# A change to a kernel

A Trainium2 kernel in raw Bass. Each change is traced through the code before it is run; then its result is given, and at the end why.

## The inputs

From the reference program:

~~~python
D_MODEL = 1024
BATCH = 1
SEQ = 512
DEPTH = 2
CHUNK = 64
Q_BLOCK = 128
N_HEADS = 4
HEAD_DIM = 128
BRANCH_W = N_HEADS * HEAD_DIM
RET_DK = HEAD_DIM
RET_DV = HEAD_DIM
GLA_DK = HEAD_DIM // 2
GLA_DV = HEAD_DIM
GLA_LOWRANK = 16
GLA_TAU = 16.0
FOX_D = HEAD_DIM
N_BRANCH = 3
D_FF = 2816
CONV_W = 3
ROPE_BASE = 10000.0
EPS = 1e-6
IN_SPLITS = (
    N_HEADS * RET_DK, N_HEADS * RET_DK, N_HEADS * RET_DV, N_HEADS * RET_DV,
    N_HEADS * GLA_DK, N_HEADS * GLA_DK, N_HEADS * GLA_DV, GLA_LOWRANK, N_HEADS * GLA_DV,
    N_HEADS * FOX_D, N_HEADS * FOX_D, N_HEADS * FOX_D, N_HEADS,
)
IN_W = sum(IN_SPLITS)
F32 = jnp.float32
N_MIXERS = 2
POOL_WINDOWS = (2, 4, 8, 16)
N_POOL_GROUPS = len(POOL_WINDOWS)
POOL_GROUP_DIM = D_MODEL // N_POOL_GROUPS
HEAD_DIM_2 = 64
N_HEADS_2 = D_MODEL // HEAD_DIM_2
D_ATTN = N_HEADS_2 * HEAD_DIM_2
ATTN_PATTERNS = ((128, 1), (512, 4), (2048, 16))
N_ATTN_GROUPS = len(ATTN_PATTERNS)
ROPE_THETA = 10000.0
NEG_INF = -1e30
def setup_inputs(seed=0):
    out = dict(first_inputs(seed))
    for name, value in second_inputs(seed + 1).items():
        if name != "x":
            out[name + "_2"] = value
    return out
def setup_inputs(seed=0):
    import zlib
    import numpy as np
    out = dict(_drawn_inputs(seed))
    spreads = {}
    factors = {'norm1_g': 4.917,
     'norm2_g': 5.738,
     'b_gla_a': 6.53,
     'b_fox_f': 6.911,
     'ret_norm_g': 8.0,
     'gla_norm_g': 8.0,
     'q_norm_g': 8.0,
     'k_norm_g': 8.0,
     'b_mg': 8.0,
     'b_conv': 8.0,
     'norm_mix_2': 8.0,
     'norm_ffn_2': 8.0,
     'pool_scale_2': 8.0,
     'attn_w_qkv_2': 3.392,
     'attn_w_out_2': 3.322}
    for name, (base, spread) in spreads.items():
        noise = np.random.default_rng([zlib.crc32(name.encode()), seed]).standard_normal(out[name].shape)
        drawn = base * np.exp(spread * noise) if base else spread * noise
        out[name] = jnp.asarray(drawn.astype(out[name].dtype))
    for name, factor in factors.items():
        out[name] = (out[name] * factor).astype(out[name].dtype)
    return out
~~~

## The kernel

This version passes the check below. Parts that the changes do not touch are left out, as marked.

~~~python
from contextlib import ExitStack
from itertools import chain
import concourse.bass as bass
import numpy as np
from concourse import mybir
F32 = mybir.dt.float32
F32R = mybir.dt.float32r
ALU = mybir.AluOpType
ACT = mybir.ActivationFunctionType
AXX = mybir.AxisListType.X
S = 512
D = 1024
# ... lines 13 to 24 left out
CON = [("ident", 128), ("tail", 128), ("window", 256), ("dil", 128), ("chunk", 2),
# ... lines 26 to 32 left out
def tables():
    i = np.arange(128)
    out = {}
    out["ident"] = np.eye(128)
# ... lines 37 to 61 left out
    out["con"] = np.concatenate([out.pop(name) for name, _ in CON], axis=1)
# ... lines 63 to 71 left out
def bc(col, n):
    return col.to_broadcast([col.shape[0], n])
# ... lines 74 to 104 left out
    def up(self, *keys):
        self.n += self.step
        for key in keys:
            key = key if isinstance(key, tuple) else (key,)
            if self.sure:
                assert self.table[key] == self.n, (self.sem, key)
            else:
                assert key not in self.table, key
            self.table[key] = self.n
        return self.sem, self.step
    def at(self, *key):
        if self.sure:
            return self.sem, self.table[key]
        return self.sem, 1
# ... lines 119 to 123 left out
    def wait_ge(self, *waits):
        for w in waits:
            if w is None:
                continue
            sem, value = w
            if self.met.get(id(sem), 0) < value:
                self.met[id(sem)] = value
                self.e.wait_ge(sem, value)
# ... lines 132 to 136 left out
class Marks:
    def __init__(self, sem):
        self.const = Mark(sem("const_set"))
        self.dense = Mark(sem("dense_product"))
        self.attn = Mark(sem("attention_product"))
        self.stat = Mark(sem("statistic_product"))
        self.hi = Mark(sem("weight_hi"))
        self.lo = Mark(sem("weight_lo"))
        self.room = Mark(sem("fox_room_cleared"))
# ... lines 146 to 148 left out
        self.vtake = Mark(sem("dve_evicted"))
        self.vattn = Mark(sem("dve_attention"))
        self.vnorm = Mark(sem("dve_norm"))
# ... lines 152 to 155 left out
        self.con = Mark(sem("constants_loaded"), 16)
# ... lines 157 to 164 left out
    def all(self):
        return [self.const, self.dense, self.attn, self.stat, self.hi, self.lo, self.room, self.atake, self.aattn,
                self.anorm, self.vtake, self.vattn, self.vnorm, *self.ring, self.ring_b, self.ring_c, *self.par,
                self.con, *self.x_in, *self.ada_in, self.cos, self.sin, self.decay, self.wa, self.ba, *self.stored]
class Kernel:
    def __init__(self, I, T, out, marks, raw, t, bank):
        self.I, self.T, self.out, self.m, self.raw, self.t, self.bank = I, T, out, marks, raw, t, bank
# ... lines 172 to 186 left out
        self.e, self.q, self.K, self.m, self.t, self.bank, self.I = e, Waits(e), K, K.m, K.t, K.bank, K.I
# ... lines 188 to 286 left out
class TensorSteps(Steps):
    def __init__(self, e, K):
        super().__init__(e, K)
        self.free = {b: None for b in K.bank}
# ... lines 291 to 305 left out
    def dot(self, out, terms, keys, waits=(), start=True, stop=True):
        e, q, m = self.e, self.q, self.m
        last = len(terms) - 1
        for k, (wh, wl, xh, xl, ready) in enumerate(terms):
# ... lines 310 to 313 left out
            if k == last:
                mm.then_inc(*m.dense.up(*keys))
# ... lines 316 to 326 left out
        self.free[b] = freed()
# ... lines 328 to 330 left out
    def projects(self, jobs, nid):
# ... lines 332 to 339 left out
        for hf in range(2 if nid else 0):
            c = halves_of(hf)
            for k in range(8):
                if hf == 0 and k in ((0, 3, 5) if self.half_left else (3, 5)):
                    next(self.norm)
                for n, key, b, (hi, lo), freed in first:
# ... lines 346 to 350 left out
                    if hf == 1 and k == 7:
                        mm.then_inc(*m.dense.up(key, ("chunk", n)))
# ... lines 353 to 382 left out
    def head_rows(self, parts, ready, keys):
        e, q, ident = self.e, self.q, self.t["ident"]
        q.wait_ge(*ready, *[self.free[b] for b, _, _ in parts])
        for j in range(4):
            for b, r, row in parts:
                c = 32 * r + j
                r = slice(32 * r, 32 * r + 32)
                mm = e.matmul(self.bank[b][:, j * 128:j * 128 + 128], bc(ident[r, c:c + 1], 128), row[r, :], start=True,
                              stop=True)
        mm.then_inc(*self.m.stat.up(*keys))
    def spread(self, cols, b, ready, key, n=4):
        e, q = self.e, self.q
        q.wait_ge(ready, self.free[b])
        for r in range(n):
            mm = e.transpose(self.bank[b][:, r * 128:r * 128 + 128], bc(cols[:, r:r + 1], 128), self.t["ident"][:, :])
# ... lines 398 to 409 left out
        self.free[b] = m.anorm.at("sd", nid, hf)
# ... lines 411 to 421 left out
    def startup(self):
        e, q, m, t = self.e, self.q, self.m, self.t
        q.wait_ge(m.const.at("eps"))
        for j, n in ((4, 56), (0, 117), (1, 66), (2, 117), (3, 66)):
            b = ("s0", "s1")[j % 2]
            q.wait_ge(self.free[b], *[p.at(0) for p in m.par], m.con.at(0))
            e.transpose(self.bank[b][:, 0:n], t["PST"][0:n, j, :], t["ident"][0:n, 0:n]).then_inc(*m.stat.up(("par", j)))
# ... lines 429 to 434 left out
    def ada_row(self, i, b, gs=range(4)):
# ... lines 436 to 438 left out
        for g in gs:
            n = 4 * i + g
            q.wait_ge(m.ada_in[n].at(1))
            for k in range(2):
                kk = 2 * g + k
                r = 32 * (kk % 4)
                mm = e.matmul(out[r:r + 32, :], bc(t["CA"][:, kk:kk + 1], 32), t["ada"][:, n % ADA_ROOM, k * 512:k * 512 + 512],
# ... lines 446 to 458 left out
        self.free[b] = m.vnorm.at("mod", 0, i)
# ... lines 460 to 479 left out
    def first_tiles(self, first):
        e, q, m, t = self.e, self.q, self.m, self.t
        for k in range(8):
            for i, (n, key, b, (hi, lo), freed) in enumerate(first):
# ... lines 484 to 488 left out
                if k == 7:
                    mm.then_inc(*m.dense.up(key, ("chunk", n)))
# ... lines 491 to 518 left out
        self.free[b] = m.vnorm.at("mod", l, q_)
    def turn_x(self, ks):
        e, q, m, t = self.e, self.q, self.m, self.t
        for k in ks:
# ... lines 523 to 525 left out
            for r in range(4):
                mm = e.transpose(self.bank[b][:, r * 128:r * 128 + 128], t["XS"][:, r, k * 128:k * 128 + 128],
                                 t["ident"][:, :])
# ... lines 529 to 544 left out
        e, q, m, t, bank, free = self.e, self.q, self.m, self.t, self.bank, self.free
# ... lines 546 to 580 left out
    def fox_inputs(self, l):
        m, t, bank = self.m, self.t, self.bank
# ... lines 583 to 587 left out
        n = self.chunk(parts, 1024, tag=("small", l))
        yield from self.tile_of(n, ("small", l), lambda: m.vtake.at("small", l))
# ... lines 590 to 609 left out
        self.free["b2"] = m.aattn.at("fsd", l, k)
    def fox_norm(self, l):
        m, t = self.m, self.t
        for h in range(4):
            if h % 2 == 0:
                parts = []
                for i in (h, 4 + h, 1 + h, 5 + h):
                    b = HEAD_BANKS[2 * (i % 2) + i // 4]
                    parts.append((b, (i % 4 + i // 4 * 2) % 4, t["foxR"][:, i // 4, :]))
                self.head_rows(parts, [m.vattn.at("fr", l, 0), m.vattn.at("fr", l, 1)],
                               [("fspread", l, i) for i in (h, 4 + h, 1 + h, 5 + h)])
                for i in (h, 4 + h, 1 + h, 5 + h):
                    self.free[HEAD_BANKS[2 * (i % 2) + i // 4]] = m.vattn.at("fn", l, i)
            yield None
    def fox_attention(self, l):
# ... lines 625 to 632 stand in the diff
            h, i = steps[n]
            b = f"s{n % 2}"
            w = 128 * (i + 1)
            o = bank[b]
            q.wait_ge(m.vattn.at("fn", l, h), m.vattn.at("fn", l, 4 + h), free[b], m.anorm.at("causalR"))
            e.matmul(o[:, 0:w], t["fq"][:, h, i * 128:w], t["fk"][:, h, 0:w], start=True, stop=False)
            e.matmul(o[:, i * 128:w], t["identR"][:, :], t["causalR"][:, :], start=False,
                     stop=True).then_inc(*m.attn.up(("fs", l, n)))
            free[b] = m.vattn.at("fm", l, n)
        def turn(n):
            h, i = steps[n]
            b = f"t{n % 2}"
            q.wait_ge(m.vattn.at("fp", l, n), free[b])
            for j in range(i + 1):
                mm = e.transpose(bank[b][:, j * 128:j * 128 + 128], t["foxP"][:, n % 3, j * 128:j * 128 + 128],
                                 t["ident"][:, :])
# ... lines 649 to 680 left out
    def gla_gates(self, l):
        e, q, m, t, bank, free = self.e, self.q, self.m, self.t, self.bank, self.free
        for u in range(2):
            o = bank[f"s{u}"]
            q.wait_ge(m.vtake.at("glr", l), m.wa.at(l), m.ba.at(l), free[f"s{u}"])
# ... lines 686 to 694 left out
        e, q, m, t, bank, free = self.e, self.q, self.m, self.t, self.bank, self.free
# ... lines 696 to 786 left out
        I, m = self.I, self.m
# ... lines 788 to 796 left out
    def out_proj(self, name, i, norm):
# ... lines 798 to 811 left out
        if kt == 8:
# ... lines 813 to 815 left out
            for i, k in enumerate(rows):
                for d, n, k0, kn, hi, lo, b in first:
# ... lines 818 to 822 left out
                    if i == 7:
                        mm.then_inc(*m.dense.up(("out", nid, d, "w"), ("chunk", n)))
# ... lines 825 to 850 left out
        I, m = self.I, self.m
# ... lines 852 to 860 left out
        I, m = self.I, self.m
# ... lines 862 to 874 left out
        I, m, t = self.I, self.m, self.t
# ... lines 876 to 892 left out
    def attn_inputs(self):
# ... lines 894 to 898 left out
        def turn_values():
            for p in turned:
                b = self.take_bank(("avr", p))
                q.wait_ge(m.atake.at("avt", p), self.free[b])
                for n in range(4):
                    c = slice(n * 128, n * 128 + 128)
                    mm = e.transpose(self.bank[b][:, c], t["aV"][:, c], t["ident"][:, :])
# ... lines 906 to 942 left out
        e, q, m, t, bank, free = self.e, self.q, self.m, self.t, self.bank, self.free
# ... lines 944 to 953 left out
    def attn_turn(self, s):
        e, q, m, t, bank, free = self.e, self.q, self.m, self.t, self.bank, self.free
# ... lines 956 to 958 left out
        for hh in range(2):
            for j in range(nt):
                c = 128 * (hh * nt + j)
                mm = e.transpose(bank[b][:, c:c + 128], t["aP"][:, s % 3, hh, j * 128:j * 128 + 128], t["ident"][:, :])
        mm.then_inc(*m.attn.up(("at", s)))
        free[b] = m.aattn.at("at", s)
    def attn_value(self, s):
        e, q, m, t, bank, free = self.e, self.q, self.m, self.t, self.bank, self.free
# ... lines 967 to 984 left out
    def attn_order(self):
        e, q, m, t, bank, free = self.e, self.q, self.m, self.t, self.bank, self.free
        V = t["aG"]
        q.wait_ge(m.vattn.at("msum", 0), free["t1"])
        for n in range(4):
            for r in range(4):
                mm = e.matmul(bank["t1"][32 * n:32 * n + 32, r:r + 5:4], t["ident"][:, r:128:4], V[:, n:n + 5:4],
# ... lines 992 to 995 left out
        m, free = self.m, self.free
# ... lines 997 to 1001 left out
    def finish(self):
        e, q, m, t, bank, free = self.e, self.q, self.m, self.t, self.bank, self.free
        def turn(r, u):
# ... lines 1005 to 1007 left out
            for k in range(4 * u, 4 * u + 4):
                q.wait_ge(m.vnorm.at("y", 1) if r >= 2 and k == 7 else m.anorm.at("y", k, part_of(8, k, r // 2)))
                mm = e.transpose(bank[b][:, (k % 4) * 128:(k % 4) * 128 + 128], t["X"][:, k, r * 128:r * 128 + 128],
                                 t["ident"][:, :])
# ... lines 1012 to 1028 left out
class ScalarSteps(Steps):
# ... lines 1030 to 1123 left out
    def startup(self):
# ... lines 1125 to 1129 left out
        q.wait_ge(m.con.at(0))
        e.activation(t["identR"][:, :], t["ident"], ACT.Copy).then_inc(*m.anorm.up(("identR",)))
# ... lines 1132 to 1167 left out
    def rope(self, key, half, scale, tmp, kept, after=None):
        e, q, m = self.e, self.q, self.m
        out = self.bank[self.K.where.get(key, "b0")]
        q.wait_ge(m.dense.at(*key), kept, after)
# ... lines 1172 to 1196 left out
        e, q, m, t, bank = self.e, self.q, self.m, self.t, self.bank
# ... lines 1198 to 1208 left out
    def fox_inputs(self, l):
        e, q, m, t = self.e, self.q, self.m, self.t
        yield from self.tile()
        FFR, FFT = t["FFR"], t["FFT"]
        z = slice(96, 100)
        q.wait_ge(m.vtake.at("small", l))
        e.activation(FFT[z, :], FFR[z, :], ACT.Abs).then_inc(*m.atake.up(("fabs", l)))
        q.wait_ge(m.atake.at("fabs", l))
        e.activation(FFT[z, :], FFT[z, :], ACT.Exp, scale=-1.0).then_inc(*m.atake.up(("fexp", l)))
        q.wait_ge(m.atake.at("fexp", l))
        e.activation(FFT[z, :], FFT[z, :], ACT.Ln, bias=t["one"][z, 0:1]).then_inc(*m.atake.up(("fln", l)))
        for i in range(8):
# ... lines 1221 to 1224 left out
            q.wait_ge(m.dense.at(*key))
            e.activation(t[("fqS", "fkS")[i // 4]][:, i % 4, :], self.bank[self.K.where.get(key, "b0")][:, :],
                         ACT.Square).then_inc(*m.atake.up(("fsq", l, i)))
        for c in range(2):
            def take(u, c=c):
                key = ("fv", l, c, u)
                q.wait_ge(m.dense.at(*key), m.stat.at("fsum", l, 1))
# ... lines 1232 to 1242 left out
        e, q, m, t, bank = self.e, self.q, self.m, self.t, self.bank
# ... lines 1244 to 1276 left out
    def gla_inputs(self, l):
        e, q, m, t = self.e, self.q, self.m, self.t
        def keep_k(u):
            key = ("gk", l, u)
            q.wait_ge(m.dense.at(*key))
# ... lines 1282 to 1285 left out
        for c in range(2):
            def keep_v(u, c=c):
                key = ("gv", l, c, u)
                q.wait_ge(m.dense.at(*key))
# ... lines 1290 to 1293 left out
        for c in range(2):
            key = ("gq", l, c)
            yield from self.tile()
            q.wait_ge(m.dense.at(*key))
# ... lines 1298 to 1300 left out
        e, q, m, t, bank = self.e, self.q, self.m, self.t, self.bank
# ... lines 1302 to 1335 left out
    def gated(self, l, which):
# ... lines 1337 to 1339 left out
        for h in range(4):
            key = ("gate", l, which, h)
            yield from self.tile()
            q.wait_ge(m.dense.at(*key), m.vtake.at("gated", l, which - 1, h) if which else None)
# ... lines 1344 to 1346 left out
    def mixing(self, l, dp, branches):
        e, q, m, t = self.e, self.q, self.m, self.t
        c = pcol(l, "b_mg")
        for n in branches:
            for u in range(2):
# ... lines 1352 to 1356 left out
                q.wait_ge(m.dense.at(*key), m.vtake.at(*before) if n or dp else None)
# ... lines 1358 to 1399 left out
    def ffn_jobs(self, i, j):
# ... lines 1401 to 1409 left out
        q.wait_ge(m.dense.at(*key), m.vtake.at("ff", i, f - 2) if f >= 2 else None)
# ... lines 1411 to 1421 left out
    def pool_mixer(self):
# ... lines 1423 to 1426 left out
        def scaled(d):
            q.wait_ge(m.dense.at("z", d))
            e.activation(t["ZH"][:, d, :], self.bank[self.K.where.get(("z", d), "b0")][:, :], ACT.Copy,
                         scale=t["PAR"][:, 552 + d:553 + d]).then_inc(*m.atake.up(("z", d)))
        def take(j):
# ... lines 1432 to 1435 left out
            q.wait_ge(m.dense.at(*key), m.vtake.at("mean", POOL_IN[j - 2]) if j >= 2 else m.vtake.at("none"))
# ... lines 1437 to 1458 left out
    def attn_inputs(self):
# ... lines 1460 to 1466 left out
        def keep_rows(u):
            key = ("av", 0, u)
            q.wait_ge(m.dense.at(*key))
# ... lines 1470 to 1472 left out
        def keep_tile(p):
            out = self.bank[self.K.where.get(("avt", p), "b0")]
            q.wait_ge(m.dense.at("avt", p), m.attn.at("avr", p - 1) if p > 2 else None)
# ... lines 1476 to 1524 left out
        e, q, m, t, bank = self.e, self.q, self.m, self.t, self.bank
# ... lines 1526 to 1569 left out
        e, q, m, t, bank = self.e, self.q, self.m, self.t, self.bank
# ... lines 1571 to 1589 left out
class VectorSteps(Steps):
# ... lines 1591 to 1622 left out
    def x_update(self, nid, d, part, gate):
# ... lines 1624 to 1627 left out
        q.wait_ge(m.dense.at("out", nid, d, part))
        if gate is None:
            a = e.tensor_tensor(X[:, d, c], out[:, c], X[:, d, c], ALU.add)
        else:
            a = e.scalar_tensor_tensor(out=X[:, d, c], in0=out[:, c], scalar=gate[:, d:d + 1], in1=X[:, d, c],
                                       op0=ALU.mult, op1=ALU.add)
        a.then_inc(*m.vnorm.up(("x", nid, d, part)))
        self.add_late(nid, d, part)
    def add_late(self, nid, d, part):
        e, q, m, t = self.e, self.q, self.m, self.t
        if self.late is not None:
# ... lines 1639 to 1641 left out
            e.tensor_tensor(t["SS"][:, c], t["SS"][:, c], t["SQ"][:, dd % 2, c], ALU.add).then_inc(
# ... lines 1643 to 1649 left out
    def x_norm(self, nid):
# ... lines 1651 to 1656 left out
        for hf in range(2):
# ... lines 1658 to 1663 left out
            for k in range(KD + 1):
                if k < KD:
                    q.wait_ge(m.stat.at("spread", nid, hf), m.vnorm.at("mods", nid // 2, nid % 2) if B is not None else None,
                              m.vnorm.at("h", nid, hf, k - 4) if k >= 4 else m.vnorm.at("h", nid, 0, k + 4) if hf else None)
                    e.scalar_tensor_tensor(out=NT[:, k % 4, :], in0=X[:, k, c], scalar=A[:, k:k + 1], in1=row[:, 0:256],
                                           op0=ALU.mult, op1=ALU.mult).then_inc(*m.vnorm.up(("nt", nid, hf, k)))
                if k:
                    j = k - 1
                    q.wait_ge(m.anorm.at("hh", nid, hf, j))
                    if B is None:
                        a = e.tensor_tensor(HL[:, j, c], NT[:, j % 4, :], HH[:, j, c].bitcast(F32), ALU.subtract)
                    else:
                        a = e.scalar_tensor_tensor(out=HL[:, j, c], in0=NT[:, j % 4, :], scalar=B[:, j:j + 1],
                                                   in1=HH[:, j, c].bitcast(F32), op0=ALU.add, op1=ALU.subtract)
                    a.then_inc(*m.vnorm.up(("h", nid, hf, j)))
                if hf == 0 and k == 3:
                    yield None
            yield None
    def startup(self):
        e, q, m, t = self.e, self.q, self.m, self.t
        q.wait_ge(m.const.at("eps"))
        for j, n in ((4, 56), (0, 117), (1, 66), (2, 117), (3, 66)):
# ... lines 1686 to 1691 stand in the diff
        c, a, z = pcol(l, "b_ada"), 4 * rows[0], 4 * q_ + 4
        q.wait_ge(m.stat.at("col", l, q_), m.vnorm.at("par", 3))
        e.tensor_tensor(t["MOD"][:, l, a:z], self.out_of(("col", l, q_))[:, 0:z - a], t["PAR"][:, c + a:c + z],
                        ALU.add).then_inc(*m.vnorm.up(*[("mod", l, r) for r in rows]))
    def first_mods(self, i):
        e, q, m, t = self.e, self.q, self.m, self.t
        two = slice(2 * i, 2 * i + 2)
        c, g = pcol(0, "b_ada"), pcol(0, "norm1_g") + 2 * i
        pairs = lambda x: x.rearrange("p (s k) -> p s k", s=2)
        q.wait_ge(m.stat.at("col", 0, i), m.vnorm.at("par", 3))
        e.tensor_tensor(pairs(t["MOD"][:, 0, 0:16])[:, :, two], pairs(self.out_of(("col", 0, i))[:, 0:4]),
                        pairs(t["PAR"][:, c:c + 16])[:, :, two], ALU.add).then_inc(*m.vnorm.up(("mod", 0, i)))
        q.wait_ge(m.vnorm.at("mod", 0, i))
        e.scalar_tensor_tensor(out=t["NA"][:, 0, two], in0=t["MOD"][:, 0, 8 + 2 * i:10 + 2 * i], scalar=1.0,
                               in1=t["PAR"][:, g:g + 2], op0=ALU.add, op1=ALU.mult).then_inc(
            *m.vnorm.up(("mods", 0, 0, i)))
# ... lines 1708 to 1720 left out
    def first_low(self, n):
# ... lines 1722 to 1724 left out
        e.tensor_tensor(t["lo"][:, n, 0:1024], self.K.raw[:, n, 0:1024], t["hi"][:, n, 0:1024].bitcast(F32),
                        ALU.subtract).then_inc(*m.vnorm.up(("lo", n)))
    def first_tiles(self):
# ... lines 1728 to 1730 left out
        def norm(k):
            q.wait_ge(m.stat.at("spread", 0, 0), m.vnorm.at("mods", 0, 0, k // 2),
                      m.vnorm.at("h", 0, 1, k - 2) if k >= 2 else None)
            e.scalar_tensor_tensor(out=NT[k % 2], in0=t["X"][:, k, :], scalar=t["NA"][:, 0, k:k + 1],
                                   in1=self.bank["t0"][:, :], op0=ALU.mult, op1=ALU.mult).then_inc(
                *m.vnorm.up(("nt", 0, 1, k)))
        def low(k):
            q.wait_ge(m.anorm.at("hh", 0, 1, k))
            e.scalar_tensor_tensor(out=t["HL"][:, k, :], in0=NT[k % 2], scalar=B[:, k:k + 1],
                                   in1=HH[:, k, :].bitcast(F32), op0=ALU.add, op1=ALU.subtract).then_inc(
# ... lines 1741 to 1748 left out
    def ada(self, l, q_):
        e, q, m, t = self.e, self.q, self.m, self.t
        AA, CA = t["AA"], t["CA"]
        for g in range(4):
# ... lines 1753 to 1756 left out
            for k in range(2):
                kk = 2 * g + k
                done = [("ada", l, q_, kk)] + ([("chunk", n)] if k and g < 3 else [])
                if kk == 0:
                    q.wait_ge(m.anorm.at("ca"), m.stat.at("col", 0, 3) if (l, q_) == (0, 4) else
                              m.vnorm.at("ada", *((l, q_ - 1) if q_ else (l - 1, 11)), "s"))
                    a = e.tensor_scalar(AA[:, :], raw[:, 0:512], CA[:, 0:1], None, ALU.mult)
                else:
                    q.wait_ge(m.vnorm.at("ada", l, q_, kk - 1))
                    a = e.scalar_tensor_tensor(out=AA[:, :], in0=raw[:, k * 512:k * 512 + 512], scalar=CA[:, kk:kk + 1],
                                               in1=AA[:, :], op0=ALU.mult, op1=ALU.add)
# ... lines 1768 to 1782 left out
    def ada_sums(self, l, q_, n, room):
        e, q, m, t = self.e, self.q, self.m, self.t
        q.wait_ge(m.vnorm.at("ada", l, q_, 7))
        e.transpose(room, t["AA"][:, :]).then_inc(*m.vnorm.up(("ada", l, q_, "t")))
# ... lines 1787 to 1789 left out
        e.tensor_reduce(t["AS"][:, 16 * i:16 * i + 16], room.rearrange("p (b i) -> p b i", i=32), AXX, ALU.add).then_inc(
# ... lines 1791 to 1799 left out
    def mods(self, l, which):
# ... lines 1801 to 1804 left out
        e.scalar_tensor_tensor(out=t["NA"][:, 2 * l + which, :], in0=t["MOD"][:, l, s + 8:s + 16], scalar=1.0,
                               in1=t["PAR"][:, c:c + 8], op0=ALU.add, op1=ALU.mult).then_inc(
# ... lines 1807 to 1812 left out
    def rope_cos(self, key, dst, scale, cos, table, more):
        self.q.wait_ge(self.m.dense.at(*key), table, more)
        self.e.scalar_tensor_tensor(out=dst, in0=self.out_of(key)[:, :], scalar=scale, in1=cos, op0=ALU.mult,
                                    op1=ALU.mult).then_inc(*self.m.vtake.up(("cosine", *key)))
    def rope_sin(self, key, dst, src, tmp, swapped, sin, table):
        e, q, m = self.e, self.q, self.m
        q.wait_ge(m.atake.at(*key), table)
        e.tensor_tensor(tmp, tmp, sin, ALU.mult).then_inc(*m.vtake.up(("sine", *key)))
        q.wait_ge(m.vtake.at("sine", *key))
        e.tensor_tensor(dst, src, swapped, ALU.add).then_inc(*m.vtake.up(key))
# ... lines 1823 to 1829 left out
    def ret_values(self, l, c):
        e, q, m, t = self.e, self.q, self.m, self.t
        def take(u):
            key = ("rv", l, c, u)
            N = t["RVM"][:, 8 * c + 4 * u:8 * c + 4 * u + 4]
            q.wait_ge(m.dense.at(*key), m.atake.at("rv", l - 1, c, u) if l else None)
            e.tensor_reduce(N, self.out_of(key)[:, :].rearrange("p (n c) -> p n c", c=128), AXX,
                            ALU.add).then_inc(*m.vtake.up(("rvs", l, c, u)))
        yield from self.project_rows(take)
    def ret_attention(self, l):
        e, q, m, t, bank = self.e, self.q, self.m, self.t, self.bank
        steps = [(h, j) for h in range(4) for j in range(4)]
        O = t["RO"]
        for n in range(19):
            if n < 16:
# ... lines 1845 to 1847 left out
                e.tensor_tensor(t["retP"][:, n % 4, 0:w], bank[f"s{n % 2}"][:, 0:w], t["decay"][:, h * S:h * S + w],
                                ALU.mult).then_inc(*m.vattn.up(("rp", l, n)))
# ... lines 1850 to 1852 left out
                e.tensor_copy(O[:, h, :], bank[("o", "t0")[h % 2]][:, :]).then_inc(*m.vattn.up(("ro", l, h)))
            yield None
        q.wait_ge(m.aattn.at("rsd", l))
        e.reciprocal(t["retR"][:, :], t["retR"][:, :]).then_inc(*m.vattn.up(("rr", l)))
        yield None
        c = pcol(l, "ret_norm_g")
        for h in range(4):
            q.wait_ge(m.stat.at("rspread", l, h), m.vattn.at("ro", l, h))
            e.scalar_tensor_tensor(out=O[:, h, :], in0=O[:, h, :], scalar=t["PAR"][:, c + h:c + h + 1],
                                   in1=bank[HEAD_BANKS[h]][:, :], op0=ALU.mult, op1=ALU.mult).then_inc(
                *m.vattn.up(("RO", l, h)))
            yield None
    def fox_inputs(self, l):
        e, q, m, t = self.e, self.q, self.m, self.t
        GLR, FFR, FFT = t["GLR"], t["FFR"], t["FFT"]
        z = slice(96, 100)
# ... lines 1869 to 1875 stand in the diff
        e.scalar_tensor_tensor(out=FFT[z, :], in0=FFR[z, :], scalar=0.0, in1=FFT[z, :], op0=ALU.min,
                               op1=ALU.subtract).then_inc(*m.vtake.up(("logf", l)))
# ... lines 1878 to 1884 stand in the diff
            if i == 4:
                self.fox_roots(l, 0)
            q.wait_ge(m.atake.at("fsq", l, i), m.stat.at("fsum", l, 0) if i >= 4 else None)
            e.tensor_copy(t[key[0]][:, i % 4, :], self.out_of(key)[:, :]).then_inc(*m.vtake.up(key))
        for c in range(2):
            yield from self.project_rows(lambda u: None)
            if c == 0:
                self.fox_roots(l, 1)
        yield None
    def fox_roots(self, l, k):
        R = self.t["foxR"][:, k, :]
        self.q.wait_ge(self.m.aattn.at("fsd", l, k))
        self.e.reciprocal(R, R).then_inc(*self.m.vattn.up(("fr", l, k)))
    def fox_norm(self, l):
        e, q, m, t, bank = self.e, self.q, self.m, self.t, self.bank
        PAR, GQ = t["PAR"], t["GQ"]
        cq, ck = pcol(l, "q_norm_g"), pcol(l, "k_norm_g")
        e.tensor_scalar(GQ[:, 0:1], PAR[:, cq:cq + 1], 128 ** -0.5, None, ALU.mult).then_inc(*m.vattn.up(("gq", l)))
        for h in range(4):
            for i, dst, col in ((h, t["fq"], GQ[:, 0:1]), (4 + h, t["fk"], PAR[:, ck:ck + 1])):
                b = HEAD_BANKS[2 * (h % 2) + i // 4]
                q.wait_ge(m.stat.at("fspread", l, i), m.vattn.at("gq", l), m.vtake.at(("fq", "fk")[i // 4], l, h))
                e.scalar_tensor_tensor(out=dst[:, h, :], in0=dst[:, h, :], scalar=col, in1=bank[b][:, :], op0=ALU.mult,
                                       op1=ALU.mult).then_inc(*m.vattn.up(("fn", l, i)))
            yield None
    def fox_attention(self, l):
        e, q, m, t, bank = self.e, self.q, self.m, self.t, self.bank
# ... lines 1912 to 1914 left out
        def top(n):
# ... lines 1916 to 1918 left out
            e.tensor_tensor_reduce(P[:, n % 3, 0:w], bank[f"s{n % 2}"][:, 0:w], CB[h % 2][:, 0:w], 1.0, -3e38, ALU.add,
                                   ALU.max, M[:, n:n + 1]).then_inc(*m.vattn.up(("fm", l, n)))
            q.wait_ge(m.vattn.at("fm", l, n))
            e.tensor_scalar(M[:, n:n + 1], M[:, n:n + 1], -1.0, None, ALU.mult).then_inc(*m.vattn.up(("fneg", l, n)))
        def scale(n):
# ... lines 1924 to 1927 left out
            e.tensor_scalar(P[:, n % 3, 0:w], P[:, n % 3, 0:w], R[:, n:n + 1], None, ALU.mult).then_inc(
                *m.vattn.up(("fp", l, n)))
        def value(h):
            q.wait_ge(m.aattn.at("ef", l, h))
            e.tensor_tensor(t["EfL"][:, h, :], bank["o"][:, :], t["EfH"][:, h, :].bitcast(F32), ALU.subtract).then_inc(
# ... lines 1933 to 1947 left out
    def gla_attention(self, l):
        e, q, m, t, bank = self.e, self.q, self.m, self.t, self.bank
        LA, TA, ED, AD, SA, GO = t["LA"], t["TA"], t["ED"], t["AD"], t["SA"], t["GO"]
        yield None
        for u in range(2):
            q.wait_ge(m.aattn.at("gln", l, u))
            e.scalar_tensor_tensor(out=LA[:, u, :], in0=bank[f"s{u}"][:, :], scalar=0.0, in1=TA[:, u, :], op0=ALU.min,
                                   op1=ALU.subtract).then_inc(*m.vattn.up(("la", l, u)))
        yield None
        yield None
        for u in range(2):
            q.wait_ge(m.aattn.at("gd", l, u), m.atake.at("gk", l, 0), m.atake.at("gk", l, 1))
            e.tensor_tensor(ED[:, u, :], ED[:, u, :], t["gk"][:, 2 * u:2 * u + 2, :].rearrange("p t c -> p (t c)"),
                            ALU.mult).then_inc(*m.vattn.up(("gk", l, u)))
# ... lines 1962 to 1964 left out
        for p2 in range(2):
            q.wait_ge(m.attn.at("gkv", l, p2), m.aattn.at("ga", l))
            for n in range(8):
                for hh in range(2):
# ... lines 1969 to 1973 left out
                    else:
                        q.wait_ge(m.vattn.at("gs", l, p2, n - 1, hh))
                        a = e.scalar_tensor_tensor(out=SA[r, p2, n, :], in0=SA[r, p2, n - 1, :],
                                                   scalar=AD[r, p2 * 8 + n:p2 * 8 + n + 1], in1=kv, op0=ALU.mult,
                                                   op1=ALU.add)
# ... lines 1979 to 1991 left out
        for h in range(4):
            q.wait_ge(m.stat.at("gspread", l, h), m.vattn.at("go", l, h))
            e.scalar_tensor_tensor(out=GO[:, h, :], in0=GO[:, h, :], scalar=t["PAR"][:, c:c + 1],
                                   in1=bank[HEAD_BANKS[h]][:, :], op0=ALU.mult, op1=ALU.mult).then_inc(
                *m.vattn.up(("GO", l, h)))
            yield None
    def gated(self, l, which):
# ... lines 1999 to 2001 left out
        for h in range(4):
            yield from self.tile()
            q.wait_ge(m.atake.at("gate", l, which, h), m.vattn.at(("RO", "GO")[which], l, h))
            e.tensor_tensor(G[:, h, :], G[:, h, :], O[:, h, :], ALU.mult).then_inc(*m.vtake.up(("gmul", l, which, h)))
            q.wait_ge(m.atake.at("gateh", l, which, h))
            e.tensor_tensor(EL[:, h, :], G[:, h, :], EH[:, h, :].bitcast(F32), ALU.subtract).then_inc(
                *m.vtake.up(("gated", l, which, h)))
    def mixing(self, l, dp, branches):
        e, q, m, t = self.e, self.q, self.m, self.t
        SG, MX = t["SG"], t["MX"]
        for n in branches:
# ... lines 2013 to 2015 left out
            for u in range(2):
# ... lines 2017 to 2019 left out
                q.wait_ge(m.dense.at("br", l, d, n), m.atake.at("mg", l, d, n))
                if n == 0:
                    q.wait_ge(m.vtake.at("mix", l, d - 2) if dp else None)
                    e.tensor_tensor(MX[:, u, :], out[:, :], SG[:, u, :], ALU.mult).then_inc(
                        *m.vtake.up(("br", l, d, 0), ("mixed", l, d, 0)))
                else:
                    e.tensor_tensor(SG[:, u, :], out[:, :], SG[:, u, :], ALU.mult).then_inc(*m.vtake.up(("br", l, d, n)))
                    q.wait_ge(m.vtake.at("br", l, d, n))
                    e.tensor_tensor(MX[:, u, :], MX[:, u, :], SG[:, u, :], ALU.add).then_inc(
                        *m.vtake.up(("mixed", l, d, n)))
        for d in (2 * dp, 2 * dp + 1) if n == 1 else ():
            q.wait_ge(m.atake.at("mh", l, d))
            e.tensor_tensor(t["ML"][:, d, :], MX[:, d % 2, :], t["MH"][:, d, :].bitcast(F32), ALU.subtract).then_inc(
# ... lines 2033 to 2067 left out
    def ffn_jobs(self, i, j):
# ... lines 2069 to 2071 left out
        if j % 2:
            key = ("gateup", i, f)
            q.wait_ge(m.dense.at(*key), m.atake.at("silu", i, f))
            e.tensor_tensor(CB[:, b, :], CB[:, b, :], self.out_of(key)[:, :], ALU.mult).then_inc(*m.vtake.up(key))
            q.wait_ge(m.atake.at("fh", i, f))
            e.tensor_tensor(t["FL"][:, f, :], CB[:, b, :], t["FH"][:, f, :].bitcast(F32), ALU.subtract).then_inc(
                *m.vtake.up(("ff", i, f)))
        elif i < 2:
# ... lines 2080 to 2083 left out
            e.scalar_tensor_tensor(out=CB[:, b, 1:S], in0=out[:, 0:S - 1], scalar=tap(1), in1=CB[:, b, 1:S],
                                   op0=ALU.mult, op1=ALU.add).then_inc(*m.vtake.up(("conv1", i, f)))
            q.wait_ge(m.vtake.at("conv1", i, f))
            e.scalar_tensor_tensor(out=CB[:, b, 2:S], in0=out[:, 0:S - 2], scalar=tap(0), in1=CB[:, b, 2:S],
                                   op0=ALU.mult, op1=ALU.add).then_inc(*m.vtake.up(("conv", i, f)))
    def ffn_up(self, i):
        yield from self.projects(range(2 * KF), (1, 3, 5, 7)[i], lambda j: self.ffn_jobs(i, j))
    def pool_mixer(self):
        e, q, m, t = self.e, self.q, self.m, self.t
        e.memset(t["U"][:, :, 0:16], 0.0).then_inc(*m.vtake.up(("none",)))
        def low(d):
            q.wait_ge(m.atake.at("ph", d))
            e.tensor_tensor(t["PL"][:, d, :], self.bank[POOL_BANKS[d % 2]][:, :], t["PH"][:, d, :].bitcast(F32),
                            ALU.subtract).then_inc(*m.vtake.up(("p", d)))
        def scaled(d):
            q.wait_ge(m.atake.at("z", d))
            e.scalar_tensor_tensor(out=t["ZL"][:, d, :], in0=self.out_of(("z", d))[:, :],
                                   scalar=t["PAR"][:, 552 + d:553 + d], in1=t["ZH"][:, d, :].bitcast(F32),
                                   op0=ALU.mult, op1=ALU.subtract).then_inc(*m.vtake.up(("z", d)))
        def take(j):
# ... lines 2104 to 2111 left out
            e.tensor_tensor_scan(W[:, :], self.out_of(("pool", d))[:, :], U[:, 16 - w:16 - w + S], 0.0, ALU.add,
                                 ALU.subtract).then_inc(*m.vtake.up(("sum", d)))
            q.wait_ge(m.vtake.at("sum", d))
            e.tensor_tensor(W[:, 0:16], W[:, 0:16], t["CT"][:, g * 16:g * 16 + 16], ALU.mult).then_inc(
                *m.vtake.up(("begin", d)))
            q.wait_ge(m.vtake.at("begin", d))
            e.scalar_tensor_tensor(out=W[:, :], in0=W[:, :], scalar=1.0 / w, in1=U[:, 16:16 + S], op0=ALU.mult,
                                   op1=ALU.subtract).then_inc(*m.vtake.up(("mean", d)))
# ... lines 2120 to 2173 left out
    def attn_heads(self):
        e, q, m, t, bank = self.e, self.q, self.m, self.t, self.bank
# ... lines 2176 to 2179 left out
        def top(s):
# ... lines 2181 to 2183 left out
            for hh in range(2):
                k = 4 * (2 * p + hh) + n
                a = e.tensor_tensor_reduce(t["aP"][:, s % 3, hh, 0:w], bank[f"s{hh}"][:, 0:w],
                                           attn_mask(t, 2 * p + hh, n), 1.0, 3e38, ALU.add, ALU.min, M[:, k:k + 1])
            a.then_inc(*m.vattn.up(("am", s)))
        def scale(s):
# ... lines 2190 to 2194 left out
            for hh in range(2):
                k = 4 * (2 * p + hh) + n
                P = t["aP"][:, s % 3, hh, 0:w]
                a = e.tensor_scalar(P, P, R[:, k:k + 1], None, ALU.mult)
# ... lines 2199 to 2219 left out
    def lse_top(self, g):
# ... lines 2221 to 2228 left out
        e.tensor_tensor(self.lse_view(LT, g), top, self.lse_view(M, g), ALU.subtract).then_inc(*m.vattn.up(("mdiff", g)))
    def lse_sum(self, g):
# ... lines 2231 to 2235 left out
        e.scalar_tensor_tensor(out=LT[:, c], in0=LT[:, c], scalar=1.0 / (h1 - h0), in1=DEN[:, c], op0=ALU.mult,
                               op1=ALU.mult).then_inc(*m.vattn.up(("mden", g)))
        q.wait_ge(m.vattn.at("mden", g))
        e.tensor_reduce(V[:, 8 * g + 4:8 * g + 8], self.lse_view(LT, g), AXX, ALU.add).then_inc(*m.vattn.up(("msum", g)))
# ... lines 2240 to 2242 left out
        both = groups(V[:, 0:24])
        return W[:, 0:4], groups(W[:, 4:16]), both[:, :, 0:4], both[:, :, 4:8]
    def group_tops(self):
# ... lines 2246 to 2250 left out
        e.tensor_tensor(share, W.unsqueeze(1).to_broadcast([128, 3, 4]), tops, ALU.subtract).then_inc(
            *m.vattn.up(("mgap",)))
    def group_shares(self):
# ... lines 2254 to 2256 left out
        e.tensor_tensor(share, share, sums, ALU.mult).then_inc(*m.vattn.up(("mw",)))
        q.wait_ge(m.vattn.at("mw"))
        e.tensor_reduce(W, share.rearrange("p g n -> p n g"), AXX, ALU.add).then_inc(*m.vattn.up(("mtot",)))
# ... lines 2260 to 2262 left out
        e.tensor_tensor(share, share, W.unsqueeze(1).to_broadcast([128, 3, 4]), ALU.mult).then_inc(
            *m.vattn.up(("mal",)))
    def attn_merge(self):
        e, q, m, t, bank = self.e, self.q, self.m, self.t, self.bank
# ... lines 2267 to 2269 left out
        for p in range(9):
            parts = [] if p == 8 else [(slice(0, 64), 1), (slice(64, 128), 2)] if G[p] is None else [(slice(0, 128), G[p])]
            for i, (r, g) in enumerate(parts):
                src = MO[r, p, :].rearrange("p (l r) -> p r l" if p < 3 else "p (r l) -> p r l", r=4)
                q.wait_ge(m.stat.at("mspread", g), m.aattn.at("mo", p), m.vattn.at("y", p - 2) if p >= 2 else None)
                e.scalar_tensor_tensor(out=F[r, p % 2, :].rearrange("p (l r) -> p r l", r=4), in0=src, scalar=3.0,
                                       in1=bank[rows[g]][r, :].rearrange("p (r l) -> p r l", r=4), op0=ALU.mult,
                                       op1=ALU.mult).then_inc(
                    *m.vattn.up(("mo", p) if i == len(parts) - 1 else ("mo", p, i)))
            if p:
                q.wait_ge(m.aattn.at("yh", p - 1))
                e.tensor_tensor(t["YL"][:, p - 1, :], F[:, (p - 1) % 2, :], t["YH"][:, p - 1, :].bitcast(F32),
                                ALU.subtract).then_inc(*m.vattn.up(("y", p - 1)))
    def finish(self):
        e, q, m, t, bank = self.e, self.q, self.m, self.t, self.bank
        def store(r):
            i = 2 * r
            q.wait_ge(m.stat.at("turned", i), m.vnorm.at("r", 8, r // 2))
            e.tensor_scalar(t["OT"][:, r, 0:512], bank[TURN_BANKS[r][0]][:, :], t["RS"][:, r:r + 1], None,
                            ALU.mult).then_inc(*m.vnorm.up(("row_out", i)))
# ... lines 2290 to 2300 left out
        e.tensor_scalar(t["X"][:, 7, 256:S], t["X"][:, 7, 256:S], t["PAR"][:, 551:552], None, ALU.mult).then_inc(
# ... lines 2302 to 2304 left out
        store(3)
def vector_program(e, K):
    schedule(VectorSteps(e, K))
def pool_program(e, K):
    q, m, t = Waits(e), K.m, K.t
    e.memset(t["ones"][:, :], 1.0).then_inc(*m.const.up("ones"))
    e.memset(t["eps"][:, :], EPS).then_inc(*m.const.up("eps"))
    for n, chunk in sorted(K.chunks.items()):
        if not chunk["split"] or n < 3:
            continue
        s, w = n % NSLOT, chunk["width"]
        q.wait_ge(m.hi.at(n))
        e.tensor_tensor(t["lo"][:, s, 0:w], K.raw[:, s, 0:w], t["hi"][:, s, 0:w].bitcast(F32), ALU.subtract).then_inc(
            *m.lo.up(n))
        if chunk["tag"] is not None and chunk["tag"][0] == "small":
            l = chunk["tag"][1]
# ... lines 2321 to 2327 stand in the diff
        s = n % NSLOT
        before = n - NSLOT
        if before >= 0 and before not in K.chunks:
            before -= NSLOT
        if before >= 0:
            mark = m.dense if ("chunk", before) in m.dense.table else m.vnorm
            q.wait_ge(mark.at("chunk", before))
        for i, (dst, src) in enumerate(K.chunks[n]["parts"]):
            landed = (m.ring[s], m.ring_b, m.ring_c)[i]
            e.dma_start(dst(K.raw[:, s, :]), src).then_inc(*landed.up(n))
    def first_rows(i):
        for g in range(4):
            n = 4 * i + g
            if n >= ADA_ROOM:
                q.wait_ge(m.stat.at("row", 0, n - ADA_ROOM))
            w = I["w_ada"][0][g * 256:(g + 1) * 256, 0:2048].rearrange("(k p) (s c) -> p k s c", p=128, s=2)
# ... lines 2344 to 2346 left out
    def layer_tables(l):
        q.wait_ge(m.dense.at("out", 2 * l, 7, 1) if l else None)
# ... lines 2349 to 2354 left out
    def attn_tables():
        q.wait_ge(m.dense.at("out", 6, 7, 1))
# ... lines 2357 to 2361 left out
    e.dma_start(t["CON"][:, :], T["con"]).then_inc(*m.con.up(0))
# ... lines 2363 to 2380 left out
def places(nc):
    with ExitStack() as ctx:
# ... lines 2383 to 2385 left out
        at = [base]
        t = {}
        def fixed(name, shape, dt=F32):
            n = int(np.prod(shape[1:])) * 4
            t[name] = nc.alloc_sbuf_tensor_at(name, shape, dt, offset=at[0])
            at[0] += (n + 31) // 32 * 32
        fixed("X", [128, 8, S])
        t["OT"] = nc.alloc_sbuf_tensor_at("OT", [128, 4, D], F32, offset=at[0])
        fixed("HH", [128, 8, S], F32R)
        fixed("HL", [128, 8, S], F32R)
        raw = nc.alloc_sbuf_tensor_at("raw", [128, NSLOT, 1024], F32, offset=at[0])
        fixed("lo", [128, NSLOT, 1024], F32R)
        fixed("hi", [128, NSLOT, 1024], F32R)
        fixed("CON", [128, CON_W])
        c = 0
        for name, n in CON:
            t[name] = t["CON"][:, c:c + n]
            c += n
        t["causal"] = t["window"][:, 128:256]
        for name, n in (("PAR", 640), ("ones", 2), ("eps", 2),
                        ("CA", 8), ("RS", 16), ("GQ", 2), ("BF", 2), ("foxM", 16), ("foxD", 16),
                        ("AD", 16), ("RVM", 16), ("aM", 64), ("aLT", 64), ("aDEN", 64), ("aR", 64), ("aL", 16)):
            fixed(name, [128, n])
# ... lines 2409 to 2414 stand in the diff
        fixed("aG", [128, 24])
        fixed("AA", [128, S])
        fixed("AS", [128, 64])
        big = (at[0] + 127) // 128 * 128
        assert big + 49 * TB <= nc.sbuf_usable_end, big + 49 * TB - nc.sbuf_usable_end
        def area(name, tile, shape, dt=F32):
            t[name] = nc.alloc_sbuf_tensor_at(name, shape, dt, offset=big + int(tile * TB))
            assert big + int(tile * TB) + int(np.prod(shape[1:])) * 4 <= big + 49 * TB, name
        area("SQ", 44, [128, 2, S])
        area("NT", 46, [128, 4, 256])
        area("SS", 48, [128, S])
        area("XS", 0, [128, 4, D])
        area("PST", 42, [128, 5, 128])
        area("ada", 8, [128, ADA_ROOM, 1024])
        area("rq", 0, [128, 4, S])
        area("rk", 4, [128, 4, S])
        area("rv", 8, [128, 4, S])
        area("fq", 12, [128, 4, S])
        area("fk", 16, [128, 4, S])
        area("fv", 20, [128, 4, S])
        area("RO", 24, [128, 4, S])
        area("EfH", 28, [128, 4, S], F32R)
        area("EfL", 32, [128, 4, S], F32R)
        area("cos1", 36, [128, S])
        area("sin1", 37, [128, S])
        area("decay", 38, [128, 4 * S])
        area("rT", 28, [128, 2, S])
        area("retP", 42, [128, 4, S])
        area("retS", 28, [128, 4, S])
        area("fqS", 16, [128, 4, S])
        area("fkS", 20, [128, 4, S])
# ... lines 2446 to 2451 stand in the diff
        area("foxT", 39, [128, 7 * S])
        area("foxC0", 31, [128, S])
        area("foxC1", 35, [128, S])
        area("gk", 0, [128, 4, 256])
        area("gv", 2, [128, 4, S])
        area("gq", 6, [128, 2, S])
        area("SA", 36, [128, 2, 8, 128])
        area("GO", 20, [128, 4, S])
        area("ErH", 12, [128, 4, S], F32R)
        area("ErL", 16, [128, 4, S], F32R)
        area("EgH", 0, [128, 4, S], F32R)
        area("EgL", 4, [128, 4, S], F32R)
        area("LA", 36, [128, 2, S])
        area("TA", 38, [128, 2, S])
        area("ED", 41, [128, 2, S])
        area("glaS", 41, [128, 4, S])
# ... lines 2468 to 2494 left out
        bank = {b: ctx.enter_context(nc.psum_tensor(b, [128, S], F32))
                for b in ("b0", "b1", "b2", "s0", "s1", "t0", "t1", "o")}
        return ctx.pop_all(), t, raw, bank
def build(nc, I, T, out):
    stack, t, raw, bank = places(nc)
# ... lines 2500 to 2553 left out
~~~

## The check

Each version is built for the chip and then run in the instruction-level simulator with its race detector on. The run must end, and the outputs must be finite and agree with the reference within bounds. A version can fail by a data race, a semaphore race, a deadlock, NaN or inf, wrong values, a read of memory that it has not written, or a refusal by the build. The simulator fills memory that was never written with NaN and refuses most reads of bytes that still belong to an earlier tile.

## Change 1, to the kernel above

~~~diff
--- before.py
+++ after.py
@@ -625,8 +625,8 @@
         e, q, m, t, bank, free = self.e, self.q, self.m, self.t, self.bank, self.free
         steps = [(h, i) for h in range(4) for i in range(4)]
         def bias(h):
-            q.wait_ge(m.vtake.at("cum", l), free["o"])
-            e.matmul(bank["o"][:, :], bc(t["ident"][:, 96 + h:97 + h], 128), t["FFT"][:, :], start=True,
+            q.wait_ge(m.vtake.at("cum", l), m.room.at("fbr", l), m.vnorm.at("bothR"), free["o"])
+            e.matmul(bank["o"][:, :], bc(t["bothR"][64:128, h:h + 1], 128), t["FBR"][64:128, :], start=True,
                      stop=True).then_inc(*m.attn.up(("fc", l, h)))
             free["o"] = m.aattn.at("fc", l, h)
         def score(n):
@@ -1686,6 +1686,9 @@
             q.wait_ge(m.stat.at("par", j))
             e.tensor_copy(t["PAR"][:, j * 128:j * 128 + n], self.bank[("s0", "s1")[j % 2]][:, 0:n]).then_inc(
                 *m.vnorm.up(("par", j)))
+        q.wait_ge(m.con.at(0))
+        e.tensor_tensor(t["bothR"][:, :], t["ident"][:, 96:100], t["ident"][:, 64:68], ALU.add).then_inc(
+            *m.vnorm.up(("bothR",)))
     def ada_add(self, l, q_):
         e, q, m, t = self.e, self.q, self.m, self.t
         rows = ada_group(l, q_)
@@ -1869,7 +1872,7 @@
         one = t["one"][z, 0:1]
         yield from self.tile()
         out = self.out_of(("small", l))
-        q.wait_ge(m.dense.at("small", l), m.room.at("fft", l))
+        q.wait_ge(m.dense.at("small", l), m.room.at("glr", l))
         e.tensor_copy(GLR[0:16, :], out[0:16, :]).then_inc(*m.vtake.up(("glr", l)))
         e.tensor_scalar(FFR[z, :], out[z, :], t["BF"][z, l:l + 1], None, ALU.add).then_inc(*m.vtake.up(("small", l)))
         q.wait_ge(m.atake.at("fln", l), m.vtake.at("small", l))
@@ -1878,7 +1881,12 @@
         q.wait_ge(m.vtake.at("logf", l))
         e.tensor_tensor_scan(FFR[z, :], bc(one, S), FFT[z, :], 0.0, ALU.mult, ALU.add).then_inc(*m.vtake.up(("scan", l)))
         q.wait_ge(m.vtake.at("scan", l))
-        e.tensor_scalar(FFT[z, :], FFR[z, :], -1.0, None, ALU.mult).then_inc(*m.vtake.up(("cum", l)))
+        FBR = t["FBR"]
+        q.wait_ge(m.room.at("fbr", l))
+        e.tensor_scalar(FBR[z, :], FFR[z, :], -1.0, None, ALU.mult).then_inc(*m.vtake.up(("cumh", l)))
+        q.wait_ge(m.vtake.at("cumh", l))
+        e.scalar_tensor_tensor(out=FBR[64:68, :], in0=FFR[z, :], scalar=-1.0, in1=FBR[z, :].bitcast(F32), op0=ALU.mult,
+                               op1=ALU.subtract).then_inc(*m.vtake.up(("cum", l)))
         for i in range(8):
             key = ("fq", l, i) if i < 4 else ("fk", l, i - 4)
             yield from self.tile()
@@ -2321,7 +2329,7 @@
             q.wait_ge(m.vnorm.at("h", 2 * l, 1, 7), m.attn.at("gz", l - 1, 1) if l else None,
                       m.attn.at("fo", l - 1, 3) if l else None)
             e.memset(t["GLR"][0:32, :], 1.0).then_inc(*m.room.up(("glr", l)))
-            e.memset(t["FFT"][:, :], 0.0).then_inc(*m.room.up(("fft", l)))
+            e.memset(t["FBR"][64:128, :].bitcast(F32), 0.0).then_inc(*m.room.up(("fbr", l)))
 def sync_program(e, K):
     q, m, t, I, T = Waits(e), K.m, K.t, K.I, K.T
     def chunk(n):
@@ -2409,6 +2417,7 @@
         fixed("WA", [128, 256])
         fixed("identR", [128, 128], F32R)
         fixed("causalR", [128, 128], F32R)
+        fixed("bothR", [128, 4], F32R)
         t["one"] = t["ones"]
         fixed("MOD", [128, 2, 48])
         fixed("NA", [128, 4, 8])
@@ -2446,6 +2455,7 @@
         area("foxR", 32, [128, 2, 128])
         area("retR", 34, [128, 128])
         area("GLR", 46, [128, S])
+        area("FBR", 46, [128, S], F32R)
         area("FFR", 47, [128, S])
         area("FFT", 48, [128, S])
         area("foxP", 36, [128, 3, S])
~~~

### Trace

1. Hunks in order.
- `bias(h)` on TensorE: an fp32 matmul over 128 rows of `ident`/`FFT` becomes a float32r matmul over partitions 64:128 of `bothR`/`FBR` into bank `o`. It adds waits on `room ("fbr", l)` and `vnorm ("bothR")`.
- VectorE `startup`: a wait on `m.con.at(0)`, then `bothR` [128, 4] = `ident[:, 96:100]` + `ident[:, 64:68]`, incrementing `vnorm`.
- VectorE `fox_inputs`: the wait on `room ("fft", l)` becomes `room ("glr", l)`.
- VectorE `fox_inputs`: the write of `FFT[z]` is replaced by two writes, `FBR[96:100]` (`cumh`) and `FBR[64:68]` (`cum`), both on `vtake`.
- GpSimd: the memset of all of `FFT` is replaced by a memset of `FBR[64:128]` through an F32 bitcast, key `fbr`.
- `places`: new fixed tensor `bothR`, and new area `FBR` at tile 46, float32r, the same offset as `GLR`.

2. Values. `bothR[p, h]` is 1 at p = 96+h and p = 64+h, else 0. For h = 0 the matmul adds `FBR[64]` and `FBR[96]`; for h = 3 it adds `FBR[67]` and `FBR[99]`. Row 96+h holds hi = round(−FFR). Row 64+h holds (FFR·−1) − hi, the remainder. The sum is −FFR[96+h], the value the old `FFT` row held. The other 56 rows meet zero weights and hold the memset's 0.0, so no NaN enters the product.

3. Semaphore values. `room`: l = 0 gives glr = 1, fbr = 2; l = 1 gives glr = 3, fbr = 4, the same counts as before with `fft` renamed. `vtake` gains one increment per layer and `vnorm` one in startup. `up` and `at` take the values from `self.table`, so every later wait shifts with them. `up(("bothR",))` and `at("bothR")` both give the key `("bothR",)`. No printed line still asks for `("fft", l)`.

4. Is the copy into `GLR[0:16]` still ordered after `e.memset(t["GLR"][0:32, :], 1.0)`? It now waits on `m.room.at("glr", l)`, which is that memset's own increment. The old wait covered it only through the later value.

5. Does removing the `FFT` memset leave an unwritten read? The printed readers now touch `FFT[z]` only. `Abs` writes it from `FFR[z]`, `Exp` and `Ln` follow behind `fabs` and `fexp`, the `logf` instruction waits on `fln`, and the scan waits on `logf`. Each read has a writer in partitions 96:100. The full-height reader was the old `bias` matmul, which is gone.

6. Did the old wait also order `FFR` and `FFT` writes after earlier users of tiles 47 and 48 (`NT`, `SS`)? GpSimd executes `q.wait_ge(m.vnorm.at("h", 2 * l, 1, 7), ...)` before both memsets, so `glr` carries the same history as `fft` did. `FFR[z]` is written after the `glr` wait, and ScalarE's `Abs` waits on `m.vtake.at("small", l)`. The chain stands.

7. `FBR` against `GLR` in tile 46. GpSimd writes `GLR` in partitions 0:32 and `FBR` in 64:128, so the two memsets share no byte and need no order between Q7 cores. Both follow the wait on `h`, `gz` and `fo`, which covers `NT` (tiles 46 and 47) and, for l = 1, layer 0's fox attention on TensorE. The `gla_gates` matmul that reads `GLR` is left out, as are areas in lines 2468 to 2494, so a reader of `GLR` rows 64 and up, or another tenant of tile 46, cannot be tested. `retP` (42 to 45) and `foxT` (39 to 45) end below tile 46.

8. Order of writes to `FBR`. The memset increments `fbr`. VectorE runs `q.wait_ge(m.room.at("fbr", l))` before `cumh`, then `q.wait_ge(m.vtake.at("cumh", l))` before reading `FBR[z]` back. TensorE waits on `cum`, `fbr` and `bothR` before each `bias(h)`. Memset, hi, lo and matmul are chained by completion increments. The next `NT` writes come after matmuls of the out-projection on TensorE, which complete in program order behind `bias`.

9. Deadlock? `bothR` depends only on the `con` DMA, and `fbr` follows `glr` with no wait in between. No cycle is added.

10. Legality of `bothR`'s instruction: both inputs are SBUF, 128 partitions, starting at partition 0, 4 fp32 columns. `ident` is written by the `CON` DMA, which `m.con.at(0)` covers with its step of 16. Nothing there is in different quadrants.

11. Legality of the `cum` instruction. `in0=FFR[z]` and `in1=FBR[z]` both start at partition 96. The Trainium skill page "VectorE: DVE Perf Modes" states that the back end refuses such an instruction when the SBUF inputs start at different partitions, and that the hang needs inputs in different quadrants. Neither condition holds. The output starts at partition 64 with 4 partitions. The same page's model treats an output quadrant different from the last one as a held instruction, so a shifted output is a form it admits.

12. The matmul. Both operands are float32r and start at partition 64 with K = 64; the output starts at PSUM partition 0 with M = 128 and N = 512, one bank. The Trainium skill page "TensorE: Matmul & The Clock Gate" requires the row position to match the operands' start at 0/32/64/96, and 64 does. The stationary operand is a step-0 broadcast of one float32r column; whether that form is allowed in float32r, the Trainium skill does not say.

13. Row tiles on bank `o`. This matmul now uses rows 64:128 only, while the value matmuls into `o` are left out. After `bias`, `free["o"] = m.aattn.at("fc", l, h)` holds the next writer, and `bias` itself waits on `free["o"]`. Each side passes through an eviction semaphore, so two TensorE writes do not overlap there.

14. Rounding of float32r operands. `bothR`, hi and lo are written with a float32r output dtype. The 56 filler rows are written by `e.memset(t["FBR"][64:128, :].bitcast(F32), 0.0)`, an fp32 write whose bytes a float32r matmul then reads. `NT` and `GLR` also write fp32 in tile 46 under other names. Zero is exact in either type, so the values are right. Whether the build demands a float32r producer for those bytes, the Trainium skill does not say, and no printed line decides it.

15. Space. `bothR` adds 16 bytes rounded to 32, moving `big` by 0 or 128 bytes. `FBR` reuses tile 46. The total cannot be formed from the printed lines.

16. Weighing. No race, unwritten read, deadlock or value error follows from the printed lines. The riskiest new access is the matmul's read of `FBR[64:128]`, written by three instructions on two engines; its order is closed by `q.wait_ge(m.vtake.at("cum", l), m.room.at("fbr", l), m.vnorm.at("bothR"), free["o"])`. The open risks are a build refusal over the fp32 memset feeding a float32r matmul or the broadcast float32r weights, then an unseen tenant of tile 46. None is shown by the code, so the forecast is a pass, with refusal by the build as the main alternative.

Verdict before the run: it passes the check (chance of passing: 57 in 100).

### Result

The version failed with a data race.

~~~text
RaceCondition: Serialization hazard (Pool instruction with Q7 core 4 writing SBUF partitions 64-79 then Pool instruction with Q7 core 0 writing SBUF partitions 64-79): the earlier instruction is Pool instruction #17 and engine Pool is only synchronized with Pool instructions through #14 when the current instruction issues; two Q7 cores both reading, or both writing, the same 16 SBUF partitions at the same time can corrupt data and hang the Pool engine (seen on trn2 hardware). Make the Pool engine wait for the earlier instruction's completion before it issues the current one.
Earlier instruction:
I-23918 :  PL TensorTensor wait:S[weight_hi]>=13 out=[dt.float32r@lo_54_set:[[6144, 128], [1, 1024]]] in=[dt.float32@raw_53_set:[[6144, 128], [1, 1024]], dt.float32@hi_55_set:[[6144, 128], [1, 1024]]] op=AluOpType.subtract  update:S[weight_lo]++1
Current instruction:
I-23921 :  PL Memset out=[dt.float32@FBR_108_set+32768:[[512, 64], [1, 512]]] mode=Const constant=0  update:S[fox_room_cleared]++1
~~~

## Trying a fix

The message pairs Pool #17, the `TensorTensor` into `lo`, with the current `FBR` memset; the Pool engine is synchronized only through #14. The subtraction starts at partition 0, so core 4 writes partitions 64-79. The memset of `FBR[64:128]` starts at partition 64, so core 0 writes those same partitions. Change 1 set this off by replacing the full-height `FFT` memset, whose core mapping matched. Different bytes do not remove the hazard. The `GLR` memset starts at partition 0 and keeps the mapping. A repair can wait for the subtraction's `lo` increment before the shifted memset. The mirror case follows: the next full-height subtraction can start while the memset runs, because its `hi` wait names no memset. A wait on `fbr` closes that side while keeping the 64-row clear.

~~~diff
--- before.py
+++ after.py
@@ -2330,5 +2330,7 @@
                       m.attn.at("fo", l - 1, 3) if l else None)
             e.memset(t["GLR"][0:32, :], 1.0).then_inc(*m.room.up(("glr", l)))
+            q.wait_ge(m.lo.at(n))
             e.memset(t["FBR"][64:128, :].bitcast(F32), 0.0).then_inc(*m.room.up(("fbr", l)))
+            q.wait_ge(m.room.at("fbr", l))
 def sync_program(e, K):
     q, m, t, I, T = Waits(e), K.m, K.t, K.I, K.T
~~~

The `lo` wait covers subtraction #17 and every earlier one; the `fbr` wait keeps later subtractions off the remapped cores. Both increments come from Pool instructions already issued, so no cycle arises, and neither a count nor the space total changes. The remaining risks are an unseen tenant or reader of tile 46, or a later fault in the float32r product that this stop hid. The two waits close both sides in each layer, so a pass is likelier. Chance of passing: 77 in 100.

The patched version passed the check.

The run confirms that the two waits clear the reported race and that the check finds no fault behind it; the patched version was not run on a chip. The `lo` wait cures the reported side. The `fbr` wait follows from the same rule, but no run tested it alone. GpSimd gives up overlap of the clear with the subtractions on either side. A full-height `FBR` clear before the `GLR` memset, with a wait between, would also keep each group on its core.

## Why change 1 failed

A GpSimd compute instruction counts its Q7 cores from its operand's start partition, and two cores must not both write, or both read, one group of 16 partitions at the same time; the message reports corruption and hangs seen on trn2. Before the change each 16-partition group kept its core. The Trainium skill page "GPSIMD Engine Reference" agrees that consecutive Pool instructions are no barrier between cores.

The trace in hindsight. Step 7 stopped short: "the two memsets share no byte and need no order between Q7 cores" holds for that pair, which shares no 16-partition group either, but shared bytes are the wrong test under the rule. No step visited the neighbours in `pool_program`: the `tensor_tensor` into `t["lo"]` before the memsets, whose `m.lo.up(n)` GpSimd did not wait on, and the next one after them.

Step 1 recorded the move from all of `FFT` to `FBR[64:128]`, yet no step asked what a start at partition 64 does to the core assignment. The printed slice and the missing wait show the hazard, so step 16's "No race, unwritten read, deadlock or value error follows from the printed lines" is false.

The open risks of steps 12 and 14 were not faults for the build: the patched version keeps the broadcast float32r weights and the F32 memset. The counts, 56 filler rows and `room` values 1 to 4, hold.

To carry over. When a change adds a GpSimd compute instruction or alters the start partition of one of its operands, compare its writes with every unwaited GpSimd write, and its reads with every unwaited GpSimd read, before and after it on the same 16-partition groups, in any tensor. Either the starts give each group the same core in both accesses, as when both start at partition 0, or GpSimd waits for the earlier instruction's completion.
